# A change to a kernel

A Trainium2 kernel in Tile. Each change is traced through the code before it is run; then its result is given, and at the end why.

## The inputs

From the reference program:

~~~python
D_MODEL = 1024
BATCH = 1
SEQ = 512
DEPTH = 1
HEAD_DIM = 64
MIX_WIDTH = D_MODEL
ATTN_WIDTH = MIX_WIDTH // 2
ATTN_Q_HEADS = ATTN_WIDTH // HEAD_DIM
ATTN_KV_HEADS = 2
KV_WIDTH = ATTN_KV_HEADS * HEAD_DIM
WINDOW = 128
ATTN_BLOCK = 128
RWKV_WIDTH = MIX_WIDTH // 4
RWKV_HEADS = RWKV_WIDTH // HEAD_DIM
DECAY_LORA = 64
ICLR_LORA = 64
RWKV_LN_EPS = 64e-5
GLA_VAL_WIDTH = MIX_WIDTH // 4
GLA_HEADS = 4
GLA_VAL_DIM = GLA_VAL_WIDTH // GLA_HEADS
GLA_KEY_WIDTH = GLA_VAL_WIDTH // 2
GLA_KEY_DIM = GLA_KEY_WIDTH // GLA_HEADS
GLA_GATE_LORA = 16
GLA_GATE_NORMALIZER = 16.0
GLA_CHUNK = 64
IN_SPLITS = (ATTN_WIDTH, KV_WIDTH, KV_WIDTH, ATTN_WIDTH,
             3 * RWKV_WIDTH, RWKV_WIDTH,
             GLA_KEY_WIDTH, GLA_KEY_WIDTH, GLA_VAL_WIDTH, GLA_VAL_WIDTH)
IN_WIDTH = 2 * ATTN_WIDTH + 2 * KV_WIDTH + 4 * RWKV_WIDTH + 2 * GLA_KEY_WIDTH + 2 * GLA_VAL_WIDTH
NORM_EPS = 1e-6
DEPTH_2 = 2
N_META = 16
BLOCK_Q = 128
ROPE_THETA = 10000.0
RMS_EPS = 1e-6
def setup_inputs(seed=0):
    out = dict(first_inputs(seed))
    for name, value in second_inputs(seed + 1).items():
        if name != "x":
            out[name + "_2"] = value
    return out
def setup_inputs(seed=0):
    import zlib
    import numpy as np
    out = dict(_drawn_inputs(seed))
    spreads = {}
    factors = {'attn_sinks': 4.357,
     'rwkv_mu_w': 8.0,
     'rwkv_a0': 4.001,
     'rwkv_k_k': 5.165,
     'rwkv_k_a': 2.887,
     'rwkv_ln_w': 3.394,
     'rwkv_ln_b': 4.687,
     'gla_gk_b': 3.448,
     'gla_norm_w': 3.373,
     'da_lambda_q1_2': 8.0,
     'da_subln_2': 3.265,
     'dsa_norm_2': 4.327,
     'dsa_idx_k_norm_2': 5.623,
     'ffn_norm_2': 2.877,
     'ffn_conv_b_2': 2.923}
    for name, (base, spread) in spreads.items():
        noise = np.random.default_rng([zlib.crc32(name.encode()), seed]).standard_normal(out[name].shape)
        drawn = base * np.exp(spread * noise) if base else spread * noise
        out[name] = __import__('jax').numpy.asarray(drawn.astype(out[name].dtype))
    for name, factor in factors.items():
        out[name] = (out[name] * factor).astype(out[name].dtype)
    return out
~~~

## The kernel

This version passes the check below. Parts that the changes do not touch are left out, as marked.

~~~python
import math
from contextlib import ExitStack
import numpy as np
import concourse.bass as bass
import concourse.tile as tile
from concourse import mybir
F32 = mybir.dt.float32
F32R = mybir.dt.float32r
BF16 = mybir.dt.bfloat16
AF = mybir.ActivationFunctionType
OP = mybir.AluOpType
AX = mybir.AxisListType
PSUM = bass.MemoryType.PSUM
P = 128
D = 1024
KT = 8
L = 512
NM = 16
T = L + NM
TH = T // 2
F = 2816
FT = F // P
NEG = -1.0e30
QT = [(0, 16, 16)] + [(16 + P * i, P, 16 + P * (i + 1)) for i in range(4)]
TB = [(P * i, min(P, T - P * i)) for i in range(5)]
VECS = [("ada_b", 24), ("norm_pre", 8), ("norm_post", 8), ("mu_rkv", 6), ("mu_w", 8), ("mu_a", 8),
# ... lines 27 to 29 left out
VOFF = {}
# ... lines 31 to 34 left out
NV = _o
FIRST = (2, 0, 4, 3, 1, 5)
class Kern:
    def __init__(self, tc, I, out, dbg=None):
        self.tc, self.nc, self.I, self.out, self.dbg = tc, tc.nc, I, out, dbg or {}
        self.n = 0
    def tap(self, name, t):
        if name in self.dbg:
            self.nc.sync.dma_start(self.dbg[name], t)
    def nm(self, s):
        self.n += 1
        return f"{s}_{self.n}"
    def t(self, tag, shape, dtype=F32, bufs=None, pool=None):
        pool = pool or self.tp
        kw = {"bufs": bufs} if bufs is not None else {}
        return pool.tile(list(shape), dtype, name=self.nm(tag), tag=tag, **kw)
    def vec(self, name, i, rows=slice(0, P)):
        o = VOFF[name] + i
        return self.vecs[rows, o:o + 1]
    def wraw(self):
        return self.t("wraw", [P, KT, P], pool=self.wp, bufs=self.wraw_bufs)
    def wload(self, src, m, k0=0, kt=KT, cols=P):
        w = self.wraw()
        self.nc.sync.dma_start(w[:, :kt, :cols], src[m, :, k0:k0 + kt, :cols])
        return w[:, :kt, :cols]
    def wsplit(self, w, m=P, kt=KT, eng=None, own=False):
        hi, lo = (self.r4([P, KT, P], F32R) if own else
                  self.t(n, [P, KT, P], F32R, pool=self.wp, bufs=b) for n, b in (("whi", self.whi_bufs), ("wlo", self.wlo_bufs)))
        self.nc.scalar.copy(hi[:, :kt, :m], w)
        (eng or self.nc.vector).tensor_tensor(lo[:, :kt, :m], w, hi[:, :kt, :m].bitcast(F32), op=OP.subtract)
        return hi, lo
    def mm3(self, ps, w, x, m=P, halves=((0, TH), (TH, TH)), start=True, stop=True, kt=KT, ks=None):
        nc = self.nc
        whi, wlo = w
        for k in ks or range(kt):
            xh, xl = x[k]
            for j, (a, b) in enumerate(((whi, xh), (whi, xl), (wlo, xh))):
                for h, (o, n) in enumerate(halves):
                    nc.tensor.matmul(ps[:m, h, :n], a[:, k, :m], b[:, o:o + n],
                                     start=start and k == 0 and j == 0,
                                     stop=stop and k == kt - 1 and j == 2)
    def mmtile(self):
        return self.t("mm", [P, 2, 512], pool=self.ps, bufs=2)
    def attile(self):
        return self.t("at", [P, 2, 512], pool=self.ps, bufs=2)
    def split(self, src, hi, lo):
        self.nc.scalar.copy(hi, src)
        self.nc.vector.tensor_tensor(lo, src, hi.bitcast(F32), op=OP.subtract)
    def token_sums(self, sq, tb=TB):
        ps = self.attile()
        for i, (o, n) in enumerate(tb):
            self.nc.tensor.matmul(ps[:n, 0, i:i + 1], sq[:, o:o + n], self.ones[:sq.shape[0], 0:1], start=True, stop=True)
        return ps
    def rsqrt_tok(self, ps, n, scale, eps):
        nc = self.nc
        ms = self.t("small", [P, 8], bufs=6)
        nc.gpsimd.memset(ms, 1.0)
        if self.tail:
            nc.vector.tensor_scalar(ms[:, :n - 1], ps[:, 0, :n - 1], scale, eps, op0=OP.mult, op1=OP.add)
            nc.vector.tensor_scalar(ms[:16, n - 1:n], ps[:16, 0, n - 1:n], scale, eps, op0=OP.mult, op1=OP.add)
        else:
            nc.vector.tensor_scalar(ms[:, :n], ps[:, 0, :n], scale, eps, op0=OP.mult, op1=OP.add)
        rs = self.t("small", [P, 8], bufs=6)
        nc.gpsimd.tensor_tensor(rs[:, :n], ms[:, :n], self.mhalf[:, :n], op=OP.pow)
        return rs
    def bcast_tok(self, rs, tb=TB):
        ps = self.attile()
        nc = self.nc
        for i, (o, n) in enumerate(tb):
            for h in range(2):
                a, b = max(o, h * TH), min(o + n, (h + 1) * TH)
                if a < b:
                    nc.tensor.matmul(ps[:, h, a - h * TH:b - h * TH], rs[:n, i:i + 1].to_broadcast([n, P]),
                                     self.ident[:n, a - o:b - o], start=True, stop=True)
        return ps
    def entry(self, x, name=None, off=0):
        nc = self.nc
        parts, acc = [], []
        def tile(k):
            if name:
                g = self.vec(name, off + k)
                hi, lo = self.htile(), self.htile()
                nc.scalar.activation(hi, x[k], AF.Copy, scale=g)
                nc.vector.scalar_tensor_tensor(lo, x[k], g, hi.bitcast(F32), op0=OP.mult, op1=OP.subtract)
                parts.append((hi, lo))
            if not acc:
                acc.append(self.t("acc", [P, T], bufs=1, pool=self.sp))
                nc.scalar.activation(acc[0], x[k], AF.Square)
            else:
                sq = self.tmp()
                nc.scalar.activation(sq, x[k], AF.Square)
                nc.vector.tensor_tensor(acc[0], acc[0], sq, op=OP.add)
        def finish():
            ps = self.rsqrt_sums(acc[0], 1.0 / D, 1e-6)
            rsb = self.t("rsb", [P, T], bufs=1, pool=self.sp)
            nc.scalar.copy(self.v2(rsb), ps[:, :, :TH])
            return parts, rsb
        return tile, finish
    def htile(self):
        return self.t("h", [P, T], F32R, bufs=16)
    def rsqrt_sums(self, sq, scale, eps):
        self.tail = True
        return self.bcast_tok(self.rsqrt_tok(self.token_sums(sq), 5, scale, eps))
    @staticmethod
    def v2(ap):
        return ap.rearrange("p (a b) -> p a b", a=2)
    def r2(self, n=L):
        return self.t("r2", [P, 516], bufs=self.r2_bufs, pool=self.bp)[:, :n]
    def r4(self, shape, dtype=F32):
        return self.t("r4", shape, dtype, bufs=self.r4_bufs, pool=self.bp)
    def b2(self, n=L):
        return self.t("b2", [P, L], bufs=self.b2_bufs, pool=self.bp)[:, :n]
    def s2(self, n=L):
        return self.t("s2", [P, L], bufs=self.s2_bufs, pool=self.bp)[:, :n]
    def pj(self):
        return self.t("pj", [P, L], bufs=2, pool=self.ps)
    def rp(self):
        return self.t("rp", [P, L], bufs=3, pool=self.ps)
    def gb(self):
        return self.t("gb", [P, L], bufs=1, pool=self.ps)
    def sb(self):
        return self.t("sb", [P, L], bufs=2, pool=self.ps)
    def proj1(self, m):
        ps = self.pj()
        self.mm3(ps[:, None, :], self.wsplit(self.wload(self.I["w_in"], m)), self.h1, halves=((0, L),))
        return ps
    def rsqrt1(self, sq, scale, eps, n, psum, guard=False):
        nc = self.nc
        sq = sq if isinstance(sq, list) else [sq]
        rhs = self.ones[:, 0:1] if n == 1 else self.blk2
        ps = psum()[:, :4 * n].rearrange("p (a b) -> p a b", b=n)
        for i in range(4):
            for j, t in enumerate(sq):
                nc.tensor.matmul(ps[:, i], t[:, i * P:(i + 1) * P], rhs, start=j == 0, stop=j == len(sq) - 1)
        r = self.t("sm1", [P, 4, 2], bufs=4, pool=self.bp)[:, :, :n]
        if guard:
            nc.vector.tensor_scalar(r, ps, eps, None, op0=OP.max)
        else:
            nc.vector.tensor_scalar(r, ps, scale, eps, op0=OP.mult, op1=OP.add)
        nc.gpsimd.tensor_tensor(r, r, self.mhalf[:, :4 * n].rearrange("p (a b) -> p a b", b=n), op=OP.pow)
        ps = psum()
        m = P // n
        for j in range(n):
            for i in range(4):
                nc.tensor.matmul(ps[j * m:(j + 1) * m, i * P:(i + 1) * P],
                                 r[:, i, j:j + 1].to_broadcast([P, m]), self.ident, start=True, stop=True)
        return ps
    def gate2(self, m):
        ps = self.proj1(m)
        g = self.t("gt", [P, L], bufs=4, pool=self.bp)
        self.nc.scalar.activation(g, ps, AF.Tanh, scale=0.5)
        self.nc.vector.scalar_tensor_tensor(g, g, 1.0, ps, op0=OP.add, op1=OP.mult)
        return g
    def ada(self, m, cact):
        w = self.wraw().rearrange("p a b -> p (a b)")
        self.nc.sync.dma_start(w, self.I["ada_wT"][m])
        col = self.t("ada", [P, 1], bufs=2, pool=self.bp)
        self.nc.vector.scalar_tensor_tensor(w, w, 1.0, cact, op0=OP.mult, op1=OP.mult, accum_out=col)
        return col
    def prepare(self, x):
        nc, I = self.nc, self.I
        V = nc.vector
        sc = lambda n, w: self.t(n, [P, w], bufs=1, pool=self.bp)
        cact, th = self.r4([P, D]), self.r4([P, D])
        nc.scalar.dma_start(cact, I["c"].to_broadcast([P, D]))
        nc.scalar.activation(th, cact, AF.Tanh, scale=0.5)
        V.scalar_tensor_tensor(cact, th, 1.0, cact, op0=OP.add, op1=OP.mult)
        V.tensor_scalar(cact, cact, 0.5, None, op0=OP.mult)
        xs = [t[:, NM:] for t in x]
        acc = self.b2()
        for k in range(KT):
            sq = self.b2() if k else acc
            nc.scalar.activation(sq, xs[k], AF.Square)
            if k:
                V.tensor_tensor(acc, acc, sq, op=OP.add)
        scale, shift, self.gate = sc("scale", 8), sc("shift", 8), sc("gate", 8)
        b1 = sc("b1", 8)
        V.tensor_scalar(b1, self.vecs[:, VOFF["ada_b"] + 8:VOFF["ada_b"] + 16], 1.0, None, op0=OP.add)
        self.h1, self.first = [], []
        rsb = self.b2()
        nc.scalar.copy(rsb, self.rsqrt1(acc, 1.0 / D, 1e-6, 1, self.sb))
        for k in range(KT + 1):
            if k < KT:
                s, b = scale[:, k:k + 1], shift[:, k:k + 1]
                V.tensor_scalar(s, self.ada(8 + k, cact), b1[:, k:k + 1], self.vec("norm_pre", k), op0=OP.add,
                                op1=OP.mult)
                V.tensor_scalar(b, self.ada(k, cact), self.vec("ada_b", k), None, op0=OP.add)
                (nc.gpsimd if k % 2 else V).tensor_tensor(xs[k], xs[k], rsb, op=OP.mult)
                nc.scalar.activation(xs[k], xs[k], AF.Identity, scale=s, bias=b)
            if k < 6:
                w = self.wload(I["w_in"], FIRST[k])
                self.first.append(self.wsplit(w, own=k < 4, eng=nc.gpsimd if k < 4 else V))
            if k:
                hi, lo = self.htile(), self.htile()
                self.split(xs[k - 1], hi[:, :L], lo[:, :L])
                self.h1.append((hi, lo))
        self.cact = cact
    def gates(self):
        for k in range(KT):
            self.nc.vector.tensor_scalar(self.gate[:, k:k + 1], self.ada(16 + k, self.cact), self.vec("ada_b", 16 + k),
                                         self.vec("norm_post", k), op0=OP.add, op1=OP.mult)
    def rwkv(self, out):
        nc, I = self.nc, self.I
        A, V = nc.scalar.activation, nc.vector
        c0 = math.exp(-0.5)
        col = lambda n, w: self.t(n, [P, w], bufs=1, pool=self.bp)
        half = col("half", 4)
        V.tensor_scalar(half[:, 0:2], self.vecs[:, VOFF["w0"]:VOFF["w0"] + 2], 0.5, None, op0=OP.mult)
        V.tensor_scalar(half[:, 2:4], self.vecs[:, VOFF["a0"]:VOFF["a0"] + 2], 0.5, None, op0=OP.mult)
# ... lines 244 to 246 left out
        pss = [self.rp(), self.rp(), self.rp(), self.pj(), self.pj(), self.sb()]
        for k in range(KT):
            for ps, w in zip(pss, self.first):
                self.mm3(ps[:, None, :], w, self.h1, halves=((0, L),), ks=(k,))
        for m, ps in zip(FIRST, pss):
            zt = self.r2(1 + L)
            nc.gpsimd.memset(zt[:, 0:1], 0.0)
            nc.scalar.copy(zt[:, 1:], ps)
            if m < 4:
                d = self.r2()
            else:
                d = self.t("vz", [P, 64 + L], bufs=2, pool=self.bp)
                nc.gpsimd.memset(d[:, :64], 0.0)
                d = d[:, 64:]
            V.tensor_tensor(d, zt[:, 0:L], zt[:, 1:], op=OP.subtract)
            V.scalar_tensor_tensor(d, d, self.vec("mu_rkv", m), zt[:, 1:], op0=OP.mult, op1=OP.add)
            z[m] = d
        raw = self.wload(I["lora"], 0)
        mu = self.wraw()
        for j, n in enumerate(("mu_w", "mu_a")):
            m = self.vecs[:, VOFF[n]:VOFF[n] + 8]
            V.tensor_tensor(mu[:, :, 64 * j:64 * j + 64], raw[:, :, 64 * j:64 * j + 64],
                            m[:, :, None].to_broadcast([P, KT, 64]), op=OP.mult)
        V.tensor_tensor(raw, raw, mu, op=OP.subtract)
        pl = [self.pj(), self.pj()]
        for ps, w in zip(pl, (raw, mu)):
            self.mm3(ps[:, None, :], self.wsplit(w), self.h1, halves=((0, L),))
        lora = self.r2()
        nc.scalar.copy(lora, pl[0])
        V.tensor_tensor(lora[:, 1:], lora[:, 1:], pl[1][:, :L - 1], op=OP.add)
        A(lora[:64], lora[:64], AF.Tanh)
        wl = self.r2(3 * P)
        nc.scalar.dma_start(wl[:64, :2 * P], I["w2"])
        nc.scalar.dma_start(wl[64:, :2 * P], I["a2"])
        self.gk2 = wl[:16, 2 * P:]
        nc.scalar.dma_start(self.gk2, I["gk2"])
        gate = [self.gate2(m) for m in (6, 7)]
        self.gates()
        yield
        bonus, AR, BK, G = [], [], [], []
        GM = {}
        for hp in range(2):
            r, k, v = z[hp], z[2 + hp], z[4 + hp]
            pz = [self.rp(), self.rp()]
            for j in range(2):
                s = slice(64 * j, 64 * j + 64)
                nc.tensor.matmul(pz[j], wl[s, hp * P:(hp + 1) * P], lora[s], start=True, stop=True)
            sg, a = self.r2(), self.r2()
            A(sg, pz[0], AF.Tanh, scale=0.5, bias=half[:, hp:hp + 1])
            A(a, pz[1], AF.Tanh, scale=0.5, bias=half[:, 2 + hp:3 + hp])
            V.tensor_scalar(sg, sg, 0.5, 0.5, op0=OP.mult, op1=OP.add)
            V.tensor_scalar(a, a, 0.5, 0.5, op0=OP.mult, op1=OP.add)
            cs, cm = self.r2(), self.r2()
            V.tensor_tensor_scan(cs, self.rmask, sg, 0.0, op0=OP.mult, op1=OP.add)
            V.tensor_tensor(cm, cs, sg, op=OP.subtract)
            A(cm, cm, AF.Exp, scale=-c0)
            eL, emL = sg, self.r2()
            A(eL, cs, AF.Exp, scale=-c0)
            A(emL, cs, AF.Exp, scale=c0)
            g8 = self.t("g8", [P, 8], bufs=2, pool=self.bp)
            V.tensor_copy(g8, eL[:, 63::64])
            G.append(g8)
            sq = cs
            A(sq, k, AF.Square, scale=self.vec("k_k", hp))
            rk = self.rsqrt1(sq, None, 1e-24, 2, self.rp, guard=True)
            kk = self.r2()
            V.scalar_tensor_tensor(kk, k, self.vec("k_k", hp), rk, op0=OP.mult, op1=OP.mult)
            ar = self.t("ar", [P, 1088], bufs=2, pool=self.bp)
            nc.gpsimd.memset(ar[:, :64], 0.0)
            arv = ar[:, 64:].rearrange("p (c j t) -> p c j t", c=8, j=2)
            bk = self.r4([P, 8, 2, 64])
            w3 = lambda t: t.rearrange("p (c t) -> p c t", c=8)
            ob, ok = (0, 1) if hp == 0 else (1, 0)
            V.tensor_tensor(arv[:, :, 0], w3(kk), w3(cm), op=OP.mult)
            nc.gpsimd.tensor_tensor(kk, kk, a, op=OP.mult)
            V.tensor_tensor(bk[:, :, ob], w3(kk), w3(emL), op=OP.mult)
            V.tensor_scalar(a, a, self.vec("k_a", hp), oka[:, hp:hp + 1], op0=OP.mult, op1=OP.add)
            k2 = kk
            nc.gpsimd.tensor_tensor(k2, k, a, op=OP.mult)
            V.tensor_tensor(bk[:, :, ok], w3(k2), w3(emL), op=OP.mult)
            V.tensor_tensor(arv[:, :, 1], w3(r), w3(eL), op=OP.mult)
            V.scalar_tensor_tensor(r, r, self.vec("r_k", hp), k2, op0=OP.mult, op1=OP.mult)
            pb = self.rp()
            nc.tensor.matmul(pb, self.blk128, r, start=True, stop=True)
            V.tensor_tensor(out[hp], v, pb, op=OP.mult)
            bonus.append(out[hp])
            for q in range(2):
                for hh in range(2):
                    ps = self.rp()
                    s = slice(64 * hh, 64 * hh + 64)
                    for c in range(4):
                        cc = 4 * q + c
                        nc.tensor.matmul(ps[:, c * P:(c + 1) * P], bk[s, cc], ar[s, 64 + cc * P:64 + cc * P + P],
                                         start=True, stop=True)
                    if q == 0:
                        GM[hp, hh] = self.r4([P, 8, P])
                    V.tensor_tensor(GM[hp, hh][:, 4 * q:4 * q + 4], ps.rearrange("p (c t) -> p c t", c=4),
                                    self.gmask[:, None, :].to_broadcast([P, 4, P]), op=OP.mult)
            V.tensor_tensor(bk.rearrange("p c j t -> p c (j t)"), bk.rearrange("p c j t -> p c (j t)"),
                            g8[:, :, None].to_broadcast([P, 8, P]), op=OP.mult)
            AR.append(ar)
            BK.append(bk)
            yield
        md = self.dp.tile([4, 64, 8, 64], F32, name="md", tag="md")
        Db = self.r2().rearrange("p (i s t) -> p i s t", i=2, s=16)
        for j, (hp, hh) in enumerate(GM):
            nc.sync.dma_start(md[j], GM[hp, hh][64 * hp:64 * hp + 64, :, 0:64])
        for j in range(4):
            src = md[j]
            for b in range(4):
                ap = bass.AP(tensor=src.tensor, offset=src.offset + 16 * b * 513, ap=[[64, 8], [512, 16], [1, 16]])
                nc.sync.dma_start(Db[32 * j + 8 * b:32 * j + 8 * b + 8, 0], ap)
        xd = self.r2().rearrange("p (i s t) -> p i s t", i=2, s=16)
        X16, tmp = xd[:, 0], Db[:, 1]
        nc.sync.dma_start(X16, I["i16"].rearrange("p (s t) -> p s t", s=16))
        for j in range(15, 0, -1):
            n = 16 - j
            V.tensor_tensor(tmp[:, :j, :n], Db[:, 0, :j, j:j + 1].to_broadcast([P, j, n]),
                            X16[:, j:j + 1, j:].to_broadcast([P, j, n]), op=OP.mult)
            V.tensor_tensor(X16[:, :j, j:], X16[:, :j, j:], tmp[:, :j, :n], op=OP.subtract)
        V.tensor_copy(xd[:, 1], X16.rearrange("p s t -> p t s"))
        xdd = self.dp.tile([P, 2, 16, 16], F32, name="xdd", tag="xdd")
# ... lines 369 to 372 left out
        X, XT = half8(), half8()
        for i, ts in enumerate((X, XT)):
            for hh in range(2):
                nc.gpsimd.memset(ts[hh], 0.0)
                for hp in range(2):
                    for b in range(4):
# ... lines 379 to 386 left out
        for hp in range(2):
            uv = self.r4([P, 8, 2, 64])
            vz = bass.AP(tensor=z[4 + hp].tensor, offset=z[4 + hp].offset - 64, ap=[list(z[4 + hp].ap[0]), [1, 64 + L]])
            for q in range(2):
                f = four()
                for c in range(4):
                    o = 64 * (4 * q + c)
                    if hp == 0:
                        nc.tensor.transpose(f[:, c], vz[:, o:o + P], self.ident)
                    else:
                        nc.tensor.transpose(f[:64, c], vz[:, o + 64:o + P], self.ident)
                nc.scalar.copy(uv[kap[hp], 4 * q:4 * q + 4].rearrange("p c h t -> p c (h t)"), f[kap[hp]])
            UV.append(uv)
        at = self.r4([P, 8, P])
        for hp in range(2):
            for q in range(2):
                f = four()
                for c in range(4):
                    o = 64 + (4 * q + c) * P
                    if hp == 0:
                        nc.tensor.transpose(f[:64, c], AR[hp][:, o:o + 64], self.ident)
                    else:
                        nc.tensor.transpose(f[:, c], AR[hp][:, o - 64:o + 64], self.ident)
                nc.scalar.copy(at[hps[hp], 4 * q:4 * q + 4], f[hps[hp]])
        for hp in range(2):
            bt = self.r4([P, 8, P])
            for q in range(2):
                f = four()
# ... lines 415 to 419 left out
        def small(f, hh):
            v = eight()
            for c in range(8):
                for hp in range(2):
                    lhsT, rhs = f(hp, c)
                    nc.tensor.matmul(v[hps[hp], c], lhsT, rhs, start=True, stop=True)
            return v
# ... lines 427 to 434 left out
        for hh in range(2):
            ps = small(lambda hp, c: (X[hh][hps[hp], c], Yt[hh][hps[hp], c]), hh)
            ps2 = small(lambda hp, c: (Yt[hh][hps[hp], c], X[hh][hps[hp], c]), hh)
            V.tensor_tensor(XT[hh], XT[hh], ps, op=OP.subtract)
            V.tensor_tensor(X[hh], X[hh], ps2, op=OP.subtract)
        Y2 = half8()
        lo, hi = [slice(64 * hp, 64 * hp + 32) for hp in range(2)], [slice(64 * hp + 32, 64 * hp + 64) for hp in range(2)]
# ... lines 442 to 469 left out
        S = self.r4([P, 8, 2, 64])
# ... lines 471 to 517 left out
    def gla(self, out):
        nc, I = self.nc, self.I
        A, V = nc.scalar.activation, nc.vector
        ps = self.pj()
# ... lines 522 to 525 left out
        A(q, self.proj1(8), AF.Copy, scale=32 ** -0.5)
# ... lines 527 to 531 left out
        A(az, pz, AF.Abs, bias=b)
        V.tensor_scalar(mz, pz, b, 0.0, op0=OP.add, op1=OP.min)
        A(az, az, AF.Exp, scale=-1.0)
        A(az, az, AF.Ln, bias=1.0)
        V.tensor_tensor(az, az, mz, op=OP.subtract)
        nb = mz
        V.tensor_tensor_scan(nb, self.rmask, az, 0.0, op0=OP.mult, op1=OP.add)
        eg, eb = self.b2(), self.b2()
        i16 = 1.0 / 16
        A(eg, az, AF.Exp, scale=-i16)
        A(eb, nb, AF.Exp, scale=-i16)
# ... lines 543 to 546 left out
        V.tensor_tensor(qe, q, eb, op=OP.mult)
        yield
        def tokens(t, dst):
            ps = self.gb()
            for i in range(4):
                nc.tensor.transpose(ps[:, i * P:(i + 1) * P], t[:, i * P:(i + 1) * P], self.ident)
            nc.scalar.copy(dst, ps.rearrange("p (a b) -> p a b", a=4))
        tk = self.dp.tile([4, P, 3, P], F32, name="tk", tag="tk")
        for j, t in enumerate((k, eg, q)):
            d = self.b2().rearrange("p (a b) -> p a b", a=4)
            tokens(t, d)
            nc.sync.dma_start(tk[:, :, j, :].rearrange("a p d -> p a d"), d)
        blk = []
        for j in range(3):
# ... lines 561 to 565 left out
            blk.append(t.rearrange("p (i d) -> p i d", i=16))
        V.tensor_tensor(w3(ke), w3(nb), w3(nb)[:, :, 63:64].to_broadcast([P, 8, 64]), op=OP.subtract)
        A(ke, ke, AF.Exp, scale=i16)
        V.tensor_tensor(ke, k, ke, op=OP.mult)
        lev = []
        for n in (32, 16):
            t = self.b2()
            t3, nb3 = (a.rearrange("p (c t) -> p c t", t=2 * n) for a in (t, nb))
            C = L // (2 * n)
            V.tensor_tensor(t3, nb3, nb3[:, :, n - 1:n].to_broadcast([P, C, 2 * n]), op=OP.subtract)
            A(t3[:, :, :n], t3[:, :, :n], AF.Exp, scale=i16)
            A(t3[:, :, n:], t3[:, :, n:], AF.Exp, scale=-i16)
# ... lines 578 to 585 left out
        for hp in range(2):
# ... lines 587 to 589 left out
            tokens(v, vtok[hp])
        gate = [self.gate2(12 + hp) for hp in range(2)]
        yield
        kb, gb, qb = blk
        Ab = self.b2(256)
        nc.gpsimd.memset(Ab, 0.0)
        fa, fb = (self.b2().rearrange("p (i d) -> p i d", i=16) for _ in range(2))
        cur = kb
        for d in range(16):
            if d:
                nxt = fa if d % 2 else fb
                V.tensor_tensor(nxt[:, d:], cur[:, d - 1:15], gb[:, d:], op=OP.mult)
                cur = nxt
            pr = self.b2().rearrange("p (i d) -> p i d", i=16)
            nc.gpsimd.tensor_tensor(pr[:, d:], cur[:, d:], qb[:, d:], op=OP.mult)
            V.tensor_reduce(Ab[:, d:16 * (15 - d) + 16:17], pr[:, d:], axis=AX.X, op=OP.add)
        ad = self.dp.tile([P, 256], F32, name="ad", tag="ad")
        nc.sync.dma_start(ad, Ab)
        yield
        AT = [self.b2().rearrange("p (h a t) -> p h a t", h=2, a=4) for _ in range(2)]
        for hb in range(2):
            nc.gpsimd.memset(AT[hb], 0.0)
            for hh in range(2):
                p3 = self.gb()[:, :256].rearrange("p (a t) -> p a t", a=4)
# ... lines 614 to 634 left out
        S = self.b2().rearrange("p (c t) -> p c t", c=8)
# ... lines 636 to 669 left out
    def swa(self, out):
        nc, I = self.nc, self.I
        A, V = nc.scalar.activation, nc.vector
        k = self.s2()
        nc.scalar.copy(k, self.proj1(18))
        vT = out[3]
        nc.scalar.copy(vT, self.proj1(19))
        vt = self.s2().rearrange("p (a b) -> p a b", a=4)
        ps = self.sb()
        for i in range(4):
            nc.tensor.transpose(ps[:, i * P:(i + 1) * P], vT[:, i * P:(i + 1) * P], self.ident)
        nc.scalar.copy(vt, ps.rearrange("p (a b) -> p a b", a=4))
        sink = self.t("sink", [P, 8], bufs=1, pool=self.bp)
        nc.scalar.dma_start(sink, I["sinks"].to_broadcast([P, 8]))
        def scores(j, n):
            if n == 0:
                q[j] = out[j]
                A(q[j], self.proj1(14 + j), AF.Copy, scale=0.125)
                g[j] = self.gate2(20 + j)
            k0 = max(0, n - 1) * P
            w = (n + 1) * P - k0
            p = self.s2().rearrange("p (a b) -> p a b", a=2)
            for g2 in range(2):
                ps = self.sb()
                s = slice(64 * g2, 64 * g2 + 64)
                h = j + 4 * g2
                nc.tensor.matmul(ps[:, :w], q[j][s, n * P:(n + 1) * P], k[s, k0:k0 + w], start=True, stop=True)
                V.scalar_tensor_tensor(p[:, g2, :w], self.dist[:, 256 - w:], -(2.0 ** -(h + 1.0)), ps[:, :w],
                                       op0=OP.mult, op1=OP.add)
            sm = self.t("sm8", [P, 8], bufs=4, pool=self.bp)
            V.tensor_reduce(sm[:, 0:2], p[:, :, :w], axis=AX.X, op=OP.max)
            V.tensor_tensor(sm[:, 0:2], sm[:, 0:2], sink[:, j::4], op=OP.max)
            V.tensor_tensor(sm[:, 2:4], sink[:, j::4], sm[:, 0:2], op=OP.subtract)
            V.tensor_scalar(sm[:, 0:2], sm[:, 0:2], -1.0, None, op0=OP.mult)
            A(sm[:, 2:4], sm[:, 2:4], AF.Exp)
            for g2 in range(2):
                A(p[:, g2, :w], p[:, g2, :w], AF.Exp, bias=sm[:, g2:g2 + 1], accum_out=sm[:, 4 + g2:5 + g2])
            V.tensor_tensor(sm[:, 2:4], sm[:, 2:4], sm[:, 4:6], op=OP.add)
            V.reciprocal(sm[:, 2:4], sm[:, 2:4])
            for g2 in range(2):
                V.tensor_scalar(p[:, g2, :w], p[:, g2, :w], sm[:, 2 + g2:3 + g2], None, op0=OP.mult)
            return p, k0, w
        def values(j, n, p, k0, w):
            nk = w // P
            pt = self.sb()[:, :2 * w].rearrange("p (a b) -> p a b", b=P)
# ... lines 715 to 720 left out
            for g2 in range(2):
                s = slice(64 * g2, 64 * g2 + 64)
                for b in range(nk):
                    nc.tensor.matmul(po[s, :P], vt[:, k0 // P + b, s], pT[:, g2 * nk + b], start=b == 0, stop=b == nk - 1)
            r = slice(n * P, (n + 1) * P)
            V.scalar_tensor_tensor(out[j][:, r], g[j][:, r], 0.5, po[:, :P], op0=OP.mult, op1=OP.mult)
        q, g, last = {}, {}, None
        for j in range(4):
            for n in range(4):
                now = (j, n, *scores(j, n))
                if last:
                    values(*last)
                last = now
                yield
        values(*last)
    def first_block(self, x):
        nc, I = self.nc, self.I
        ctx = ExitStack()
        self.wraw_bufs, self.whi_bufs, self.wlo_bufs = 3, 2, 2
        self.wp = ctx.enter_context(self.tc.tile_pool(name="weights1", bufs=1))
        self.r2_bufs, self.r4_bufs, self.b2_bufs, self.s2_bufs = 12, 10, 12, 7
        self.bp = ctx.enter_context(self.tc.tile_pool(name="b1", bufs=1))
        self.dp = ctx.enter_context(self.tc.tile_pool(name="scratch", bufs=1, space=bass.MemoryType.DRAM))
        self.ps = ctx.enter_context(self.tc.tile_pool(name="psum1", bufs=1, space=PSUM))
        for k in range(KT):
            nc.sync.dma_start(x[k][:, NM:], I["xT"][k * P:(k + 1) * P])
        c = lambda n, w: (lambda t: (nc.scalar.dma_start(t, I[n]), t)[1])(self.t(n, [P, w], bufs=1, pool=self.bp))
        self.prepare(x)
        self.rmask, self.blk2, self.blk128, self.dist = c("rmask", L), c("blk2", 2), c("blk128", P), c("dist", 256)
        self.gmask, self.m16 = c("gmask", P), c("m16", 64)
        if "h1" in self.dbg:
            for k in range(KT):
                nc.sync.dma_start(self.dbg["h1"][k * P:(k + 1) * P], self.h1[k][0][:, :L].bitcast(F32))
        outs = [t[:, NM:] for t in x]
        for _ in self.rwkv(outs[4:6]):
            pass
        steps = [iter(self.gla(outs[6:8])), iter(self.swa(outs[:4]))]
        for i in [0, 1, 1] * 8:
            next(steps[i], None)
# ... lines 760 to 762 left out
        parts = []
        for j, o in enumerate(outs):
            if "yc" in self.dbg:
                nc.sync.dma_start(self.dbg["yc"][j * P:(j + 1) * P], o)
# ... lines 767 to 769 left out
        y = []
        for m in range(KT):
            ps = self.pj()
            self.mm3(ps[:, None, :], self.wsplit(self.wload(I["w_out"], m)), parts, halves=((0, L),))
            t = self.r2()
            nc.scalar.copy(t, ps)
            sq = self.b2()
            nc.scalar.activation(sq, ps, AF.Square)
            if m:
                nc.vector.tensor_tensor(acc, acc, sq, op=OP.add)
            else:
                acc = sq
            y.append(t)
            nc.scalar.dma_start(x[m], I["xTm"][m * P:(m + 1) * P])
        rsb = self.rsqrt1(acc, 1.0 / D, 1e-6, 1, self.sb)
        for m in range(KT):
            nc.vector.scalar_tensor_tensor(y[m], y[m], self.gate[:, m:m + 1], rsb, op0=OP.mult, op1=OP.mult)
            nc.vector.tensor_tensor(x[m][:, NM:], x[m][:, NM:], y[m], op=OP.add)
        ctx.close()
    def rope(self, ps, out):
        nc = self.nc
        raw = self.tmp()
        rot = self.tmp()
        nc.scalar.copy(self.v2(raw), ps[:, :, :TH])
        for b in range(4):
            nc.sync.dma_start(rot[32 * b:32 * b + 32], raw[32 * (b ^ 1):32 * (b ^ 1) + 32])
        nc.vector.tensor_tensor(self.v2(out), ps[:, :, :TH], self.v2(self.cos), op=OP.mult)
        nc.vector.tensor_tensor(rot, rot, self.sin, op=OP.mult)
        nc.vector.tensor_tensor(out, out, rot, op=OP.add)
    def tmp(self):
        return self.t("tmp", [P, T], bufs=4, pool=self.sp)
    def stacked(self, t, dup):
        nc = self.nc
        raw = self.t("dup", [P, 2, T], bufs=1, pool=self.ap)
        hs = [slice(0, 64), slice(64, P)]
        for c, s in enumerate(hs):
            for o in hs:
                nc.sync.dma_start(raw[o, c], t[s])
        if dup:
            hi, lo = (self.ks() for _ in range(2))
            nc.scalar.copy(hi, raw)
            nc.vector.tensor_tensor(lo, raw, hi.bitcast(F32), op=OP.subtract)
            return hi, lo
        hi = self.t("qs", [P, 2, T], F32R, bufs=2, pool=self.ap)
        nc.scalar.activation(hi, raw, AF.Copy, scale=0.125)
        for c, s in enumerate(hs):
            o = hs[1 - c]
            nc.vector.scalar_tensor_tensor(hi[o, c], raw[o, c], 0.125, hi[o, c].bitcast(F32), op0=OP.mult,
                                           op1=OP.subtract)
        return hi
    def ks(self):
        return self.t("ks", [P, 2, T], F32R, bufs=4, pool=self.ap)
    def rope_tables(self, rsb):
        nc = self.nc
        nc.vector.tensor_tensor(self.cos, self.cos, rsb, op=OP.mult)
        nc.vector.tensor_tensor(self.sin, self.sin, rsb, op=OP.mult)
    def head_proj(self, W, h, hx, rsb, o, eng=None):
        raws = [self.wload(W, 8 * j + h) for j in range(3)]
        res = [o, self.t("tk", [P, T], bufs=self.ahead, pool=self.ap), self.t("tv", [P, T], bufs=self.ahead, pool=self.ap)]
        for j in range(3):
            ps = self.mmtile()
            self.mm3(ps, self.wsplit(raws[j], eng=eng), hx)
            if j < 2:
                self.rope(ps, res[j])
            else:
                self.nc.vector.tensor_tensor(self.v2(res[j]), ps[:, :, :TH], self.v2(rsb), op=OP.mult)
        return res
    def v_tokens(self, vT):
        nc = self.nc
        ps = self.attile()
        f = ps.rearrange("p a b -> p (a b)")
        for j, (o, n) in enumerate(TB):
            nc.tensor.transpose(f[:n, j * P:(j + 1) * P], vT[:, o:o + n], self.ident)
        vt = self.t("vtok", [P, 5, P], bufs=2, pool=self.ap)
        nc.scalar.copy(vt[:, 0:4], f[:, 0:512].rearrange("p (a b) -> p a b", b=P))
        nc.scalar.copy(vt[:16, 4], f[:16, 512:640])
        return vt
    def scores(self, q, k, i, bias):
        nc = self.nc
        o, r, nk = QT[i]
        pieces = [(0, nk)] if nk <= 512 else [(0, TH), (TH, TH)]
        one = self.attile() if nk <= 512 else None
        res = []
        for c in range(2):
            ps = one or self.attile()
            for h, (k0, n) in enumerate(pieces):
                b = bias(i, k0, n)
                y = ps[:r, c if one else h]
                w = max(n, 256)
                for j in range(2):
                    nc.tensor.matmul(y[:, :w], q[:, c, o:o + r], k[j][:, c, k0:k0 + w], start=j == 0,
                                     stop=j == 1 and b is None)
                if b:
                    nc.tensor.matmul(y[:, b[0]:n], b[1], b[2], start=False, stop=True)
            if not one:
                res.append((ps[:r, :, :TH], (c,)))
        return res or [(one[:r, :, :nk], (0, 1))]
    def ptile(self, i):
        return self.t(f"p{i}", [P, 2, QT[i][2]], bufs=2, pool=self.ap)
    def softmax(self, q, k, i, bias):
        nc = self.nc
        o, r, nk = QT[i]
        p = self.ptile(i)
        m = self.t("small", [P, 8], bufs=6)
        sm = self.t("small", [P, 8], bufs=6)
        for ps, cs in self.scores(q, k, i, bias):
            if len(cs) == 2:
                nc.vector.tensor_reduce(m[:r, 0:2], ps, axis=AX.X, op=OP.max, negate=True)
                for c in cs:
                    nc.scalar.activation(p[:r, c, :nk], ps[:, c], AF.Exp, bias=m[:r, c:c + 1],
                                         accum_out=sm[:r, c:c + 1])
            else:
# ... lines 882 to 887 left out
    def transposed(self, ptiles):
        nc = self.nc
        aT = self.t("aT", [P, 1280], bufs=2, pool=self.ap)
        last = self.t("aTl", [16, 5, 16], bufs=2, pool=self.ap)
# ... lines 892 to 920 left out
        return main, last
    def pv(self, ps, vt, aT, cols, rows):
        nc = self.nc
        main, last = aT
# ... lines 925 to 941 left out
    def tables(self):
        self.cos = self.t("cos", [P, T], bufs=1, pool=self.ap)
        self.sin = self.t("sin", [P, T], bufs=1, pool=self.ap)
        self.nc.scalar.dma_start(self.cos, self.I["cos"])
        self.nc.scalar.dma_start(self.sin, self.I["sin"])
    def diff_attention(self, x, finish, tile):
        nc, I = self.nc, self.I
        ctx = ExitStack()
        self.ap = ctx.enter_context(self.tc.tile_pool(name="da", bufs=1))
# ... lines 951 to 966 left out
        self.rope_tables(rsb)
        def bias(i, k0, n):
            o, r, nk = QT[i]
            a, d = max(nk - r, k0), nk - r
            if a >= k0 + n:
                return None
            return a - k0, self.identb[:r, :r], self.tri[:r, a - d:k0 + n - d]
        def subln(o, sq):
            pr = self.rsqrt_sums(sq, 1.0 / P, 1e-6)
            nc.vector.tensor_tensor(self.v2(o), self.v2(o), pr[:, :, :TH], op=OP.mult)
        O = [self.t(f"o{h}", [P, T], bufs=1, pool=self.ap) for h in range(8)]
        proj, st, sqs = {}, {}, {}
        def project(h):
            if h < 8:
                proj[h] = self.head_proj(I["da_w_qkv"], h, hx, rsb, O[h])
        def stack(h):
            if h < 8:
                st[h] = self.stacked(proj[h][0], False), self.stacked(proj[h][1], True)
# ... lines 985 to 1025 left out
    def dsa_attention(self, x, finish, tile):
        nc, I = self.nc, self.I
        ctx = ExitStack()
        self.ap = ctx.enter_context(self.tc.tile_pool(name="dsa", bufs=1))
# ... lines 1030 to 1033 left out
        W = I["dsa_w_in"]
        ps = self.mmtile()
        self.mm3(ps, self.wsplit(self.wload(W, 28, cols=72), m=72), hx, m=72)
# ... lines 1037 to 1040 left out
        sq = self.tmp()
# ... lines 1042 to 1054 left out
        ps = self.attile()
# ... lines 1056 to 1083 left out
        O = [self.t(f"o{h}", [P, T], bufs=1, pool=self.ap) for h in range(8)]
        proj, st = {}, {}
        def project(h, eng=None):
            if h < 8:
                proj[h] = self.head_proj(W, h, hx, rsb, O[h], eng)
        def stack(h):
            if h < 8:
                st[h] = self.stacked(proj[h][0], False), self.stacked(proj[h][1], True)
# ... lines 1092 to 1095 left out
        for i in range(1, 5):
# ... lines 1097 to 1110 left out
            keep[i] = kb
        def bias(i, k0, n):
            if i == 0:
                return 0, self.identb[:16, :16], self.tri[:16, :16]
            return 0, self.identb, keep[i][:, k0:k0 + n]
# ... lines 1116 to 1134 left out
    def conv_ffn(self, x, finish, tile, layer):
        nc, I = self.nc, self.I
        ctx = ExitStack()
        fp = ctx.enter_context(self.tc.tile_pool(name=f"ffn{layer}", bufs=1))
# ... lines 1139 to 1141 left out
        W = I["ffn_w_up"][layer]
# ... lines 1143 to 1168 left out
        KS = [(0, 8), (8, 8), (16, 6)]
# ... lines 1170 to 1177 left out
    def second_block(self, x):
        pool = self.tc.tile_pool
        with pool(name="weights2", bufs=1) as self.wp, pool(name="second", bufs=1) as self.sp, \
                pool(name="psum2", bufs=2, space=PSUM) as self.ps:
            self.layers(x)
# ... lines 1183 to 1207 left out
    def tapx(self, name, x):
        if name in self.dbg:
            for k in range(KT):
                self.nc.sync.dma_start(self.dbg[name][k * P:(k + 1) * P], x[k])
    def setup(self, ctx):
        tc, nc, I = self.tc, self.nc, self.I
        self.cp = ctx.enter_context(tc.tile_pool(name="const", bufs=1))
        self.tp = ctx.enter_context(tc.tile_pool(name="work", bufs=6))
        c = lambda n, s, d=F32: self.cp.tile(list(s), d, name=n, tag=n)
# ... lines 1217 to 1224 left out
def pack(inputs):
# ... lines 1226 to 1236 left out
    A = {"vecs": np.concatenate([col(v[n]) for n, _ in VECS], axis=1)}
# ... lines 1238 to 1244 left out
    def tiles(w):
        k, m = w.shape
        w = np.concatenate([w, np.zeros((k, -m % P), np.float32)], axis=1)
        return w.reshape(k // P, P, -1, P).transpose(2, 1, 0, 3)
# ... lines 1249 to 1258 left out
    A["w_in"] = tiles(w[:, order])
# ... lines 1260 to 1270 left out
    A["rmask"] = np.tile((np.arange(L) % 64 != 0).astype(np.float32), (P, 1))
# ... lines 1272 to 1274 left out
    A["gmask"] = np.tile(np.concatenate([s < t, s <= t], axis=1), (2, 1)).astype(np.float32)
    A["m16"] = np.tile(((s // 16) % 2 == 1) & (t // 16 == s // 16 - 1), (2, 1)).astype(np.float32)
    A["i16"] = np.tile(np.eye(16, dtype=np.float32).reshape(1, 256), (P, 1))
# ... lines 1278 to 1280 left out
def body(tc, I, out):
    k = Kern(tc, I, out)
    with ExitStack() as ctx:
        k.setup(ctx)
        xp = ctx.enter_context(tc.tile_pool(name="x", bufs=1))
        x = [xp.tile([P, T], F32, name=f"x{j}", tag=f"x{j}") for j in range(KT)]
        k.first_block(x)
        k.second_block(x)
def kernel(**inputs):
    import concourse.bacc as bacc
    from concourse.bass_utils import run_bass_kernel_spmd
    A = pack(inputs)
    nc = bacc.Bacc("TRN2", target_bir_lowering=False, num_devices=1)
    I = {n: nc.dram_tensor(f"in_{n}_dram", a.shape, mybir.dt.from_np(a.dtype), kind="ExternalInput").ap()
         for n, a in A.items()}
    out = nc.dram_tensor("out_0_dram", (D, L), F32, kind="ExternalOutput").ap()
    with tile.TileContext(nc) as tc:
        body(tc, I, out)
    r = run_bass_kernel_spmd(nc, [{f"in_{n}_dram": a for n, a in A.items()}], core_ids=[0])
    return np.ascontiguousarray(r.results[0]["out_0_dram"].T)[None]
~~~

## The check

Each version is built for the chip and then run in the instruction-level simulator with its race detector on. The run must end, and the outputs must be finite and agree with the reference within bounds. A version can fail by a data race, a semaphore race, a deadlock, NaN or inf, wrong values, a read of memory that it has not written, or a refusal by the build. The simulator fills memory that was never written with NaN and refuses most reads of bytes that still belong to an earlier tile. Tile gives a tile its slot at its first write; tiles of one tag take their slots in the order in which the code first writes them, while other ready work may be reordered; a deadlock over slots is found when the kernel is built. The race detector takes semaphore waits and drains, with what follows from them, as order. Queue order serves between TensorE's matmuls and transposes, except in the row-tile case below; on another engine it does not order a compute instruction's write after an earlier compute instruction's read, whatever the distance. It also counts as data races, when nothing orders them, two engines on one PSUM bank and 32-partition quadrant, reads included; two matmuls from different row tiles of one tiling mode into one bank and quadrant; and two Pool instructions in which different Q7 cores both read or both write the same 16 partitions, the cores being counted from each operand's start partition. A wait on an engine's compute instruction covers its earlier compute instructions. Most reads of SBUF or PSUM bytes last written under another tensor's name are refused, padding included.

## Change 1, to the kernel above

~~~diff
--- before.py
+++ after.py
@@ -53,8 +53,8 @@
         return self.vecs[rows, o:o + 1]
     def wraw(self):
         return self.t("wraw", [P, KT, P], pool=self.wp, bufs=self.wraw_bufs)
-    def wload(self, src, m, k0=0, kt=KT, cols=P):
-        w = self.wraw()
+    def wload(self, src, m, k0=0, kt=KT, cols=P, to=None):
+        w = to if to is not None else self.wraw()
         self.nc.sync.dma_start(w[:, :kt, :cols], src[m, :, k0:k0 + kt, :cols])
         return w[:, :kt, :cols]
     def wsplit(self, w, m=P, kt=KT, eng=None, own=False):
@@ -146,6 +146,8 @@
         return self.t("b2", [P, L], bufs=self.b2_bufs, pool=self.bp)[:, :n]
     def s2(self, n=L):
         return self.t("s2", [P, L], bufs=self.s2_bufs, pool=self.bp)[:, :n]
+    def ar(self):
+        return self.t("ar", [P, 1088], bufs=2, pool=self.bp)
     def pj(self):
         return self.t("pj", [P, L], bufs=2, pool=self.ps)
     def rp(self):
@@ -163,14 +165,15 @@
         sq = sq if isinstance(sq, list) else [sq]
         rhs = self.ones[:, 0:1] if n == 1 else self.blk2
         ps = psum()[:, :4 * n].rearrange("p (a b) -> p a b", b=n)
-        for i in range(4):
-            for j, t in enumerate(sq):
-                nc.tensor.matmul(ps[:, i], t[:, i * P:(i + 1) * P], rhs, start=j == 0, stop=j == len(sq) - 1)
+        last = len(sq) - 1
+        for j, t in enumerate(sq):
+            for i in range(4):
+                nc.tensor.matmul(ps[:, i], t[:, i * P:(i + 1) * P], rhs, start=j == i == 0, stop=j == last and i == 3)
         r = self.t("sm1", [P, 4, 2], bufs=4, pool=self.bp)[:, :, :n]
         if guard:
             nc.vector.tensor_scalar(r, ps, eps, None, op0=OP.max)
         else:
-            nc.vector.tensor_scalar(r, ps, scale, eps, op0=OP.mult, op1=OP.add)
+            nc.scalar.activation(r, ps, AF.Copy, scale=scale, bias=eps)
         nc.gpsimd.tensor_tensor(r, r, self.mhalf[:, :4 * n].rearrange("p (a b) -> p a b", b=n), op=OP.pow)
         ps = psum()
         m = P // n
@@ -179,9 +182,9 @@
                 nc.tensor.matmul(ps[j * m:(j + 1) * m, i * P:(i + 1) * P],
                                  r[:, i, j:j + 1].to_broadcast([P, m]), self.ident, start=True, stop=True)
         return ps
-    def gate2(self, m):
+    def gate2(self, m, tag="gt", bufs=4):
         ps = self.proj1(m)
-        g = self.t("gt", [P, L], bufs=4, pool=self.bp)
+        g = self.t(tag, [P, L], bufs=bufs, pool=self.bp)
         self.nc.scalar.activation(g, ps, AF.Tanh, scale=0.5)
         self.nc.vector.scalar_tensor_tensor(g, g, 1.0, ps, op0=OP.add, op1=OP.mult)
         return g
@@ -195,7 +198,7 @@
         nc, I = self.nc, self.I
         V = nc.vector
         sc = lambda n, w: self.t(n, [P, w], bufs=1, pool=self.bp)
-        cact, th = self.r4([P, D]), self.r4([P, D])
+        cact, th = self.r4([P, D]), self.ar()[:, :D]
         nc.scalar.dma_start(cact, I["c"].to_broadcast([P, D]))
         nc.scalar.activation(th, cact, AF.Tanh, scale=0.5)
         V.scalar_tensor_tensor(cact, th, 1.0, cact, op0=OP.add, op1=OP.mult)
@@ -222,7 +225,8 @@
                 (nc.gpsimd if k % 2 else V).tensor_tensor(xs[k], xs[k], rsb, op=OP.mult)
                 nc.scalar.activation(xs[k], xs[k], AF.Identity, scale=s, bias=b)
             if k < 6:
-                w = self.wload(I["w_in"], FIRST[k])
+                to = self.ar()[:, :D].rearrange("p (a b) -> p a b", a=KT) if k < 4 else None
+                w = self.wload(I["w_in"], FIRST[k], to=to)
                 self.first.append(self.wsplit(w, own=k < 4, eng=nc.gpsimd if k < 4 else V))
             if k:
                 hi, lo = self.htile(), self.htile()
@@ -265,12 +269,12 @@
         mu = self.wraw()
         for j, n in enumerate(("mu_w", "mu_a")):
             m = self.vecs[:, VOFF[n]:VOFF[n] + 8]
-            V.tensor_tensor(mu[:, :, 64 * j:64 * j + 64], raw[:, :, 64 * j:64 * j + 64],
+            nc.gpsimd.tensor_tensor(mu[:, :, 64 * j:64 * j + 64], raw[:, :, 64 * j:64 * j + 64],
                             m[:, :, None].to_broadcast([P, KT, 64]), op=OP.mult)
-        V.tensor_tensor(raw, raw, mu, op=OP.subtract)
+        nc.gpsimd.tensor_tensor(raw, raw, mu, op=OP.subtract)
         pl = [self.pj(), self.pj()]
         for ps, w in zip(pl, (raw, mu)):
-            self.mm3(ps[:, None, :], self.wsplit(w), self.h1, halves=((0, L),))
+            self.mm3(ps[:, None, :], self.wsplit(w, eng=nc.gpsimd), self.h1, halves=((0, L),))
         lora = self.r2()
         nc.scalar.copy(lora, pl[0])
         V.tensor_tensor(lora[:, 1:], lora[:, 1:], pl[1][:, :L - 1], op=OP.add)
@@ -311,7 +315,7 @@
             rk = self.rsqrt1(sq, None, 1e-24, 2, self.rp, guard=True)
             kk = self.r2()
             V.scalar_tensor_tensor(kk, k, self.vec("k_k", hp), rk, op0=OP.mult, op1=OP.mult)
-            ar = self.t("ar", [P, 1088], bufs=2, pool=self.bp)
+            ar = self.ar()
             nc.gpsimd.memset(ar[:, :64], 0.0)
             arv = ar[:, 64:].rearrange("p (c j t) -> p c j t", c=8, j=2)
             bk = self.r4([P, 8, 2, 64])
@@ -685,7 +689,7 @@
             if n == 0:
                 q[j] = out[j]
                 A(q[j], self.proj1(14 + j), AF.Copy, scale=0.125)
-                g[j] = self.gate2(20 + j)
+                g[j] = self.gate2(20 + j, "gs", 2)
             k0 = max(0, n - 1) * P
             w = (n + 1) * P - k0
             p = self.s2().rearrange("p (a b) -> p a b", a=2)
~~~

### Trace

1. The diff, hunk by hunk.
- `wload` gains `to=`, a destination used in place of a `wraw` slot.
- `ar()` names the existing tag "ar", [P, 1088] F32, bufs 2, in `bp`.
- `rsqrt1`: the `i` and `j` loops swap, only the first matmul has `start`, only the last has `stop`. The unguarded evacuation moves from Vector to `nc.scalar.activation(..., AF.Copy, scale, bias=eps)`.
- `gate2` takes `tag` and `bufs`.
- `prepare`: `th` comes from "ar" instead of "r4", and the raw weights for k < 4 land in "ar" tiles instead of "wraw".
- `rwkv`: the lora products, the subtract and the split residue go to Pool. `ar` now comes from the helper.
- `swa`: gates use the new tag "gs", bufs 2.

2. `rsqrt1` groups. The PSUM tile is [P, 512] F32, one whole 2 KiB bank. With one entry in `sq`: i=0 has start, and i=1, 2, 3 have start False. Do the last three add onto old data? The Trainium skill's PSUM page says that `first_mm` clears the written bits of the whole bank over the quadrants written, and that a matmul without it overwrites where the bit is clear. The output covers 128 partitions, so all four quadrants are cleared. Columns for i=1..3 are therefore overwritten. With two entries, j=0 writes all four column groups and j=1 adds to each. The values equal the old ones. TensorE keeps issue order here.

3. `rsqrt1` evacuation. Scalar may read PSUM, and `r` is [P, 4, n] F32 in SBUF, the same shape as `ps`. Copy computes scale * in + bias with scale 1/1024 and bias 1e-6 as immediates, which is the same affine as before. The only printed call with `scale=None` has `guard=True` and stays on Vector. Pool's `pow` reads `r` after a dependency that Tile draws from the tile accesses. The operands are legal.

4. "ar" rotation in `prepare`. First writes in order are: `th` slot 0, k=0 raw slot 1, k=1 raw slot 0, k=2 raw slot 1, k=3 raw slot 0. Does slot 0 come free for k=1? The last reader of `th` is `V.scalar_tensor_tensor(cact, th, 1.0, cact, ...)`, traced before the loop. The last readers of each raw tile are the Scalar copy and the Pool subtract inside `wsplit`, and neither waits on a later "ar" tile. The two "ar" tiles of `rwkv` come after. No slot cycle exists.

5. Shape of `to`. `self.ar()[:, :D]` is 1024 columns, viewed as [P, 8, 128], and `w[:, :8, :128]` is fully written by the DMA. `wsplit` reads only that. The 64 unused columns are not read.

6. "r4" count. At the end of the `prepare` loop `cact` and 4 * 2 split halves are live, 9 of 10 slots. Before, `th` was a tenth "r4" tile, last read before the loop. This loosens the ring but leaves `r4_bufs` at 10.

7. Pool work in `rwkv`. `mu` is written in two halves, j=0 columns 0..63 and j=1 columns 64..127, then `raw - mu` reads both. Operands start at partition 0, so each core reads only its own partitions. All are in SBUF. The residue subtract to F32R on Pool has the same form as the `eng=nc.gpsimd` splits in `prepare`. The source of `mu`, `self.vecs`, is SBUF, since `c` makes const-pool tiles.

8. "gs" lifetime. `scores(1, 0)` allocates g[1] while g[0] awaits `values(0, 3)`: two live. `values(0, 3)` is then traced, long before g[2] at `scores(2, 0)`. The last trip, j=3, holds g[2] and g[3]. Two slots suffice, and "gt" keeps four slots for the two `rwkv` and two `gla` gates.

9. Space. "gs" adds 2 * 2048 = 4096 bytes per partition, and no bufs count or tile is reduced anywhere: "gt" is still 4, "r4" 10, "wraw" 3. Bytes per partition of the pools open together during `first_block`:
- x: 8 * 2112 = 16896
- h: 16 * 2112 = 33792, small: 6 * 32 = 192, running 50880
- wraw 12288, whi 8192, wlo 8192, running 79552
- r2: 12 * 2064 = 24768, running 104320
- r4: 10 * 4096 = 40960, running 145280
- b2: 12 * 2048 = 24576, running 169856
- s2: 7 * 2048 = 14336, running 184192
- vz: 2 * 2304 = 4608, running 188800
- gt: 4 * 2048 = 8192, running 196992
- ar: 2 * 4352 = 8704, running 205696
- rmask 2048, blk2 8, blk128 512, dist 1024, gmask 512, m16 256, running 210056
- scale, shift, gate, b1 128; half 16; ada 8; g8 64; sm1 128; sm8 128; sink 32, running 210560.

10. That is the version before, without at least the const pool (`setup` is partly left out), `oka` and padding. The Trainium skill's SBUF page gives 224 KiB active less 16 KiB descriptor scratch, about 208 KiB or 212992 bytes. The passing kernel thus has at most 2432 bytes for its constants, plausible for `ident`, `ones`, `mhalf` and `vecs`. With "gs" the printed tags alone reach 214656, which is 1664 bytes above 212992 before any constant is counted.

11. Could a pool be closed by then? `wp`, `bp` and `ps` all sit in the `ctx` closed at the end of `first_block`. "work" and "x" belong to the outer context. "h" uses "work" through the default in `t`. All coexist, and the unseen lines can only add tags, since the diff changes none of them. The moves into "ar" relieve pressure on "r4" and "wraw" but give no bytes back.

12. Weighing. The arithmetic, slot rotations, Pool operands and written bits all hold. The one fault is space, met at build time and certain on every schedule if the 208 KiB limit is exact. The remaining doubt is the word "about" on that limit. The forecast is that the build refuses the kernel for lack of SBUF.

Verdict before the run: the build refuses it (chance of passing: 17 in 100).

### Result

The version was refused by the build.

~~~text
ValueError: Not enough space for pool "b1" with 132.28125 kb per partition, max_allocated=0 in MemoryType.SB. There was 128.625 kb per partition left
  Pool allocated at kernel.py:746
  line 1302, in kernel: body(tc, I, out)
  line 1287, in body: with ExitStack() as ctx:
~~~

## Trying a fix

Step 10 found it: pool "b1" needs 132.28125 kb against 128.625 left, 3.65625 over, and "gs" added 4. `swa` having left "gt", its two gates in `rwkv` and two in `gla` never overlap, so two slots serve.

~~~diff
--- before.py
+++ after.py
@@ -183,5 +183,5 @@
                                  r[:, i, j:j + 1].to_broadcast([P, m]), self.ident, start=True, stop=True)
         return ps
-    def gate2(self, m, tag="gt", bufs=4):
+    def gate2(self, m, tag="gt", bufs=2):
         ps = self.proj1(m)
         g = self.t(tag, [P, L], bufs=bufs, pool=self.bp)
~~~

Two 2048-byte slots fewer bring "b1" to 128.28125 kb, 0.34375 below the limit. The gates of `gla` now wait for the last uses of those of `rwkv`, but that generator is exhausted before `gla` starts, so each wait looks backward in the trace. What remains is a fault hidden behind the build error, such as the single `start` in `rsqrt1`, whose written bits were traced as sound. Passing is likely. Chance of passing: 88 in 100.

The patched version passed the check.

The run confirms the cause: with "gt" at two slots the pool fits, and no other fault shows. It ran only the whole change, in the simulator; the patched version was not run on a chip. The patch cures the fault. It gives up writing the gates of `gla` while those of `rwkv` are still held. One slot fewer for "r4" would return 4096 bytes too, but that is untested. The lines that read the gates of `rwkv` and `gla` are left out, so that two slots serve them rests on the passing run.

## Why change 1 failed

The deciding rule, that a pool must fit in the bytes left per partition, comes from the message. Before the change one tag, "gt", served `rwkv`, `gla` and `swa` with four slots, and "b1" fitted with 352 bytes to spare. Two "gt" slots and two "gs" slots hold that same total. Moving `th` and four raw weights into "ar" freed nothing, since `r4_bufs` and `wraw_bufs` stay.

On a chip. The build refuses this version, so no program exists and nothing reaches a chip.

The trace in hindsight. Steps 9 and 10 decided it, and both hold: 4096 bytes added against at most 2432 free. Recounted, the printed tags sum to 210560 bytes before and 214656 after, 1664 over 212992. The sum leaves out at least the const pool, `oka` and padding, which the trace says, so the true shortfall of 3744 is larger than 1664. The limit rested on the skill's "about 208 KiB", and step 12 kept that as its doubt; the result settles it against the kernel. The `rsqrt1` grouping, the "ar" rotation, the Pool operands and two "gs" slots also stand in the patched version, and its check in the simulator found no fault in them.

To carry over. When a change gives a tile its own tag in a nearly full pool, add bufs times tile bytes for the new tag, and subtract only for tags whose bufs or largest tile really shrinks or that lose their last user; moving some users away from a tag returns no bytes while its count and its largest tile stay.
